# One decoder layer step: feed-forward, windowed attention, state-space scan, memory attention

A Trainium2 kernel in Tile, and a series of changes to it. Each change is traced through the code, then its result is given.

The kernel runs one decoder layer over 1056 tokens, 1024 prompt and 32 sample, held feature-major and cut into three parts of 352 columns that are taken in `ORDER`. Wide matmuls run as three passes over high and low halves (`PASSES`) and accumulate in PSUM banks, which ScalarE and VectorE evacuate. Windowed attention works on blocks of 128 queries: `scores` writes a softmax tile into a rotating buffer of `sts`, and `combine` transposes it, multiplies by the values and overwrites the queries in `qT`. Preparation work is a generator, `prep`, whose steps `filler()` slips between the matmuls of `down`. Tagged tiles with a fixed number of slots hold most on-chip data, and semaphores derived from the traced reads and writes order the engines.

## The inputs

The reference program's inputs, by name, type and shape:

~~~text
x_prompt: float32 [1, 1024, 1024]
x_sample: float32 [8, 4, 1024]
state_ssm_re: float32 [8, 32, 64]
state_ssm_im: float32 [8, 32, 64]
cache_swa_k: float32 [8, 128, 2, 64]
cache_swa_v: float32 [8, 128, 2, 64]
cache_mem_k: float32 [8, 256, 4, 256]
cache_mem_v: float32 [8, 256, 4, 256]
mem_prompt: float32 [1, 256, 1024]
ffn1_pre_g: float32 [1024]
ffn1_w_gate: float32 [1024, 2816]
ffn1_w_up: float32 [1024, 2816]
ffn1_w_down: float32 [2816, 1024]
ffn1_post_g: float32 [1024]
mix_pre_g: float32 [1024]
w_in: float32 [1024, 1280]
ssm_a_re: float32 [32, 64]
ssm_a_im: float32 [32, 64]
ssm_log_step: float32 [32]
ssm_b_re: float32 [32, 64, 16]
ssm_b_im: float32 [32, 64, 16]
ssm_c_re: float32 [32, 16, 64]
ssm_c_im: float32 [32, 16, 64]
ssm_d: float32 [512]
ssm_w_glu: float32 [512, 512]
ssm_b_glu: float32 [512]
attn_sinks: float32 [8]
ssm_out_g: float32 [512]
attn_out_g: float32 [512]
w_out: float32 [1024, 1024]
mix_post_g: float32 [1024]
mem_norm_g: float32 [1024]
w_mem_q: float32 [1024, 1024]
w_mem_k: float32 [1024, 1024]
w_mem_v: float32 [1024, 1024]
w_mem_o: float32 [1024, 1024]
xa_pre_g: float32 [1024]
xa_post_g: float32 [1024]
ffn2_pre_g: float32 [1024]
ffn2_w_gate: float32 [1024, 2816]
ffn2_w_up: float32 [1024, 2816]
ffn2_w_down: float32 [2816, 1024]
ffn2_post_g: float32 [1024]
~~~

## The kernel

This version passes the check below. Parts that the changes do not touch are left out, as marked.

~~~python
import math
import concourse.bass as bass
import concourse.tile as tile
from concourse import mybir
F32 = mybir.dt.float32
F32R = mybir.dt.float32r
I32 = mybir.dt.int32
AF = mybir.ActivationFunctionType
ALU = mybir.AluOpType
AX = mybir.AxisListType
PSUM = bass.MemoryType.PSUM
NT = 352
NP = 1024
NTOK = 1056
NH = 22
EPS = 1e-6
ORDER = (2, 0, 1)
P_ATT, P_SSM, P_U, P_GLU, P_MEM = 0, 10000, 20000, 25000, 30000
MAGIC = 12582912.0
PASSES = ((0, 0), (0, 1), (1, 0))
F_A = (0, 0, 1, 1)
G_FFN1_PRE, G_FFN1_POST, G_MIX_PRE, G_MIX_POST, G_XA_PRE, G_XA_POST, G_FFN2_PRE, G_FFN2_POST, G_MEM, G_CAT = range(10)
SP_W, SP_WS, SP_M, SP_C, SP_CS, SP_COS, SP_SIN, SP_N = 0, 64, 192, 320, 464, 592, 720, 848
def decoder_step(tc, a, o):
    nc = tc.nc
    v, sc, gp, pe, sy = nc.vector, nc.scalar, nc.gpsimd, nc.tensor, nc.sync
    def pool(name, side):
        return tc.alloc_tile_pool(name=name, bufs=1, side=side, reuse_waits="tile")
# ... lines 29 to 31 left out
    pbase = tc.alloc_tile_pool(name="pbase", bufs=1, space=PSUM)
    ps = [tc.alloc_tile_pool(name="psum", bufs=1, space=PSUM)]
# ... lines 34 to 36 left out
    def X(t, shape=(128, 8, NT), dtype=F32R):
        return xp[0].tile(list(shape), dtype, name=f"X{t}", tag=f"X{t}", bufs=2)
    def R(tag, shape, bufs=1, dtype=F32, p=None):
        return (p or rp[0]).tile(list(shape), dtype, name=tag, tag=tag, bufs=bufs)
    def K(i):
        return kp_.tile([128, 2816], F32, name=f"K{i}", tag=f"K{i}", bufs=1)
    def K8(i):
        return K(i).rearrange("p (k n) -> p k n", n=NT)
    def Q(n=NT):
        return sm.tile([128, NT], F32, name="q", tag="q", bufs=3)[:, :n]
    def S(n=NT):
        return sm.tile([128, NT], F32, name="sq", tag="sq", bufs=2)[:, :n]
    def tiny(w=8, tag="ti", bufs=12):
        return sm.tile([128, 8], F32, name=tag, tag=tag, bufs=bufs)[:, :w]
    turn = [ps[0]] * 6
    def bank():
        turn.append(turn.pop(0))
        return turn[-1].tile([128, 512], F32, name="mm", tag="mm", bufs=turn.count(turn[-1]))
    def pbank():
        return pbase.tile([128, 512], F32, name="px", tag="px", bufs=2)
    def wbank(tag, bufs=1):
        return ps[0].tile([128, 512], F32, name=tag, tag=tag, bufs=bufs)
    def at(base):
        tc.cur_priority = base
    def cload(p, name, shape):
        t = p.tile(shape, F32, name="c_" + name)
        sy.dma_start(t, a[name])
        return t
    def scratch(name, shape):
        return tc.dram_tile(shape, F32, name=name)
    def stage(src, raw=None, width=1024):
        if raw is None:
            raw = wp.tile([128, 1024], F32, name="raw", tag="raw", bufs=2)[:, :width]
        sy.dma_start(raw, src)
        return raw
    def loadw(src, raw=None, width=1024):
        if raw is None:
            raw = stage(src, width=width)
        w = wp.tile([128, 2, 1024], F32R, name="w", tag="w", bufs=6)[:, :, :width]
        sc.activation(w[:, 0], raw, AF.Copy)
        v.tensor_sub(w[:, 1], raw, w[:, 0].bitcast(F32))
        return w
    def mm3(p, w, col, x, k, first, last, n=NT):
        for i, (wa, xa) in enumerate(PASSES):
            pe.matmul(p, w[:, wa, col:col + 128], x[xa][:, k, :n],
                      start=first and i == 0, stop=last and i == 2)
    def total(n=NT):
        return sm.tile([128, NT], F32, name="tot", tag="tot", bufs=2)[:, :n]
    def addsq(tot, c, first, n=NT, eng=v):
        q = tot if first else S(n)
        sc.activation(q, c, AF.Square)
        if not first:
            eng.tensor_add(tot, tot, q)
    def sqsum(chunks, n=NT, eng=v):
        tot = total(n)
        for i, c in enumerate(chunks):
            addsq(tot, c, i == 0, n, eng)
        return tot
    def rsqrt(ms, y, t):
        v.tensor_scalar(y.bitcast(I32), ms.bitcast(I32), -0.5, float(0x5F1FFFF9), op0=ALU.mult, op1=ALU.add)
        v.scalar_tensor_tensor(t, y, -0.703952253, y, op0=ALU.mult, op1=ALU.mult)
        v.tensor_mul(t, t, ms)
        v.scalar_tensor_tensor(y, t, 0.703952253 * 2.38924456, y, op0=ALU.add, op1=ALU.mult)
        v.tensor_mul(t, y, y)
        v.tensor_mul(t, t, ms)
        v.tensor_scalar(ms, t, 0.375, -1.25, op0=ALU.mult, op1=ALU.add)
        v.tensor_mul(t, t, ms)
        v.scalar_tensor_tensor(y, t, 1.875, y, op0=ALU.add, op1=ALU.mult)
    def column(n):
        nb = -(-n // 128)
        w = -(-n // nb)
        return w, [min(m * w, n - w) for m in range(nb)]
    def spread_out(p, r, n):
        w, starts = column(n)
        for m, j in enumerate(starts):
            pe.matmul(p[:, 8 + j:8 + j + w], r[:w, m:m + 1].to_broadcast([w, 128]), ident[:w, :w],
                      start=True, stop=True)
        return p[:, 8:8 + n]
    def rstd(tot, n=NT, factor=1.0, tag="y", bufs=2, cols=None, p=None):
        w, starts = column(n)
        p = pbank() if p is None else p
        for m, j in enumerate(starts):
            pe.matmul(p[:w, m:m + 1], tot[:, j:j + w], ones[:, 0:1], start=True, stop=True)
        nb = len(starts)
        ms, r, t = tiny(nb), tiny(nb) if cols is None else cols, tiny(nb)
        v.tensor_scalar(ms[:w], p[:w, 0:nb], factor, EPS, op0=ALU.mult, op1=ALU.add)
        rsqrt(ms[:w], r[:w], t[:w])
        y = sm.tile([128, NT], F32, name=tag, tag=tag, bufs=bufs)[:, :n]
        sc.activation(y, spread_out(p, r, n), AF.Copy)
        return y
    def rstd_wide(tot, tag="y", bufs=2):
        p = pbank()[:, :NT]
        y = sm.tile([128, NT], F32, name=tag, tag=tag, bufs=bufs)
        pe.matmul(p, ones, tot, start=True, stop=True)
        v.tensor_scalar(tot, p, 1.0, EPS, op0=ALU.mult, op1=ALU.add)
        rsqrt(tot, y, S())
        return y
    def rstd_last(chunks):
        w, starts = column(NT)
        ps_ = [pbank(), pbank(), bank()]
        for k, c in enumerate(chunks):
            q = S()
            sc.activation(q, c, AF.Square)
            for p, j in zip(ps_, starts):
                pe.matmul(p[:w, 0:1], q[:, j:j + w], ones[:, 0:1], start=k == 0, stop=k == len(chunks) - 1)
        ms, r, t = tiny(3), tiny(3), tiny(3)
        for m, p in enumerate(ps_):
            v.tensor_scalar(ms[:w, m:m + 1], p[:w, 0:1], 1.0, EPS, op0=ALU.mult, op1=ALU.add)
        rsqrt(ms[:w], r[:w], t[:w])
        return spread_out(ps_[2], r, NT)
    def split(x, hi, lo):
        sc.activation(hi, x, AF.Copy)
        v.tensor_sub(lo, x, hi.bitcast(F32))
    def gain(i, k):
        return gains[:, i * 8 + k:i * 8 + k + 1]
    def normed(x, gi, rs, hi, lo):
        t = Q()
        v.scalar_tensor_tensor(t, x, gi, rs, op0=ALU.mult, op1=ALU.mult)
        split(t, hi, lo)
    def half(hi, lo, h, gi, k):
        sc.activation(hi[:, k], h[:, k], AF.Copy, scale=gain(gi, k))
        v.scalar_tensor_tensor(lo[:, k], h[:, k], gain(gi, k), hi[:, k].bitcast(F32),
                               op0=ALU.mult, op1=ALU.subtract)
    def halves(t, h, gi):
        hi, lo = X(t), X(t)
        for k in range(8):
            half(hi, lo, h, gi, k)
        return hi, lo
    def pre_rstd(h, eng=v):
        return rstd(sqsum([h[:, k] for k in range(8)], eng=eng), tag="rs", bufs=3)
    def prenorm(t, h, gi, wide=False):
        hi, lo, tot = X(t), X(t), total()
        for k in range(8):
            half(hi, lo, h, gi, k)
            addsq(tot, h[:, k], k == 0)
        return hi, lo, (rstd_wide if wide else rstd)(tot, tag="rs", bufs=3)
    def postnorm(y, gi, resid, wide=False, last=False):
        ch = [y[:, k] for k in range(8)]
        rs = rstd_last(ch) if last else (rstd_wide if wide else rstd)(sqsum(ch))
        for k in range(8):
            v.scalar_tensor_tensor(y[:, k], y[:, k], gain(gi, k), rs, op0=ALU.mult, op1=ALU.mult)
            v.tensor_add(y[:, k], resid(k), y[:, k])
    def hidden(bufs):
        return R("hid", [128, 2, 2, NT], bufs, F32R)
    def gate_up(x, w, out):
        pg, pu = bank(), bank()
        for p, ww in ((pg, w[0]), (pu, w[1])):
            for k in range(8):
                mm3(p[:, :NT], ww, k * 128, x, k, k == 0, k == 7)
        s = R("sg", [128, NT], 2)
        v.tensor_mul(s, pg[:, :NT], x[2])
        sc.activation(s, s, AF.Silu)
        v.tensor_mul(s, s, pu[:, :NT])
        sc.dma_start(out, s)
    def down(wd, h, y, parts, rs=None, filler=lambda: None):
        for c0, n in parts:
            p = [bank() if c < 6 else pbank() for c in range(n)]
            for k in range(0, NH, 2):
# ... lines 195 to 200 left out
                else:
                    raw = wp.tile([128, 1024], F32, name="raw", tag="raw", bufs=2)
                    for j in range(2):
                        sy.dma_start(raw[:, 512 * j:512 * j + 512], wd[k + j][:, c0 * 128:c0 * 128 + 512])
                    w = loadw(None, raw)
                    ws = [w[:, :, 0:512], w[:, :, 512:1024]]
                for j in range(2):
                    for c in range(n):
                        for q, (wa, xa) in enumerate(PASSES):
                            pe.matmul(p[c][:, :NT], ws[j][:, wa, c * 128:c * 128 + 128], hid[:, j, xa],
                                      start=k + j == 0 and q == 0, stop=k + j == NH - 1 and q == 2)
                    filler()
            for c in range(n):
                if rs is not None:
                    v.tensor_mul(y[:, c0 + c], p[c][:, :NT], rs)
                elif c % 2:
                    v.tensor_copy(y[:, c0 + c], p[c][:, :NT])
                else:
                    sc.activation(y[:, c0 + c], p[c][:, :NT], AF.Copy)
    def slot(dtype=F32R):
        return xp[0].tile([128, 4, NT], dtype, name="xq", tag="xq", bufs=8)
# ... lines 222 to 224 left out
        def halves_of(name, x, to=None):
            hi, lo = to or (slot(), slot())
            sc.activation(hi, x, AF.Copy)
            v.tensor_sub(lo, x, hi.bitcast(F32))
            ops[name] = (hi, lo)
        def both(x):
            return x[:, 0:4], x[:, 4:8]
# ... lines 232 to 244 left out
    def pair_weights(src, j, raws, free):
# ... lines 246 to 250 left out
        def halves_of(name, x):
            if not free:
                w = wp.tile([128, 2, 2, 512], F32R, name="w", tag="w", bufs=6)
                free.extend((w[:, 0], w[:, 1]))
            w = ops[name] = free.pop(0)
            sc.activation(w[:, 0], x, AF.Copy)
            v.tensor_sub(w[:, 1], x, w[:, 0].bitcast(F32))
# ... lines 258 to 269 left out
    def pair_products(w, x, out, c21):
        def product(p, a_, b_, start):
            for k in range(4):
                for i, (wa, xa) in enumerate(PASSES):
                    pe.matmul(p, w[a_][:, wa, k * 128:k * 128 + 128], x[b_][xa][:, k],
                              start=start and k == 0 and i == 0, stop=k == 3 and i == 2, skip_group_check=True)
        pa, pb, pd = (bank()[:, :NT] for _ in range(3))
        p1, u, z = R("sg", [128, NT], 2), Q(), Q()
        product(pa, "a11", "b11", True)
        sc.activation(p1, pa, AF.Copy)
        yield
# ... lines 281 to 294 left out
    def pair_gate_up(x, wg, wu, hs, home, filler=lambda: None):
        gs = K8(home).rearrange("p (i k) n -> p i k n", i=2)
        free, prev = [], None
        def raws(n):
            if n % 2:
                return [R("raw2", [128, 1024], 2) for _ in range(2)]
            return [wp.tile([128, 1024], F32, name="raw", tag="raw", bufs=2) for _ in range(2)]
        def finish(n, steps, h):
            next(steps)
            j, g = n // 2, gs[:, n // 2 % 2]
            if n % 2 == 0:
                sc.activation(g[:, 0:3], g[:, 0:3], AF.Silu)
            else:
                v.tensor_mul(h[:, 0:3], h[:, 0:3], g[:, 0:3])
                for i in range(2):
                    sc.dma_start(hs[i][:, 2 * j:2 * j + 2], h[:, 1:3] if i else h[:, 0::3])
            filler()
# ... lines 312 to 327 left out
    def norm_in_place(y, gi):
        rs = rstd_wide(sqsum([y[:, k] for k in range(8)]))
        for k in range(8):
            v.scalar_tensor_tensor(y[:, k], y[:, k], gain(gi, k), rs, op0=ALU.mult, op1=ALU.mult)
    def by_chunk(src):
        def get(k):
            x = total()
            sy.dma_start(x, src[:, k])
            return x
        return get
    gains = cload(const, "gains", [128, 88])
    r0 = wp.tile([128, 1024], F32, name="raw", tag="raw", bufs=2)
    def load_r0(i):
        sy.dma_start(r0[:, 512 * i:512 * i + 512], a["wg1"][0][:, 512 * i:512 * i + 512])
    def load_x(i, src, between=None):
        x = K8(i)
        for k in range(0, 8, 2):
            sy.dma_start(x[:, k:k + 2], src[:, k:k + 2])
            if between and k == 0:
                between()
        return x
# ... lines 349 to 354 left out
    ones = const.tile([128, 128], F32, name="ones")
    v.memset(ones, 1.0 / 1024)
    rho = const.tile([128, 32], F32, name="rho")
# ... lines 358 to 365 left out
    def memory_kv(L):
        def half():
            return wp.tile([128, 2, 1024], F32R, name="w", tag="w", bufs=6).rearrange(
                "p a (b n) -> p (a b) n", n=256)
        hi, lo = half(), half()
        tot = sm.tile([128, NT], F32, name="tot", tag="tot", bufs=2)[:, :256]
        for f in range(2):
            raw = wp.tile([128, 1024], F32, name="raw", tag="raw", bufs=2).rearrange("p (k n) -> p k n", n=256)
# ... lines 374 to 384 left out
        rc = const.tile([128, 2], F32, name="rc")
# ... lines 386 to 408 left out
    def ssm_prep():
        B = K(3)
        pos = [0]
        def take(n):
            r = B[:, pos[0]:pos[0] + n]
            pos[0] += n
            assert pos[0] <= 2816
            return r
        def tt(out, x, y, op=ALU.mult):
            v.tensor_tensor(out, x, y, op)
        def stt(out, x, s, y, op0, op1):
            v.scalar_tensor_tensor(out, x, s, y, op0=op0, op1=op1)
        def ts(out, x, s1, s2=None, op0=ALU.mult, op1=None):
            if s2 is None:
                v.tensor_scalar(out, x, s1, None, op0=op0)
            else:
                v.tensor_scalar(out, x, s1, s2, op0=op0, op1=op1)
        s1 = take(1)
        lre, lim = take(288), take(288)
        LR = lre.rearrange("p (g j) -> p g j", j=9)
        LI = lim.rearrange("p (g j) -> p g j", j=9)
        tbc, tbs = take(224), take(224)
        TBC = tbc.rearrange("p (k g) -> p k g", g=32)
        TBS = tbs.rearrange("p (k g) -> p k g", g=32)
# ... lines 433 to 449 left out
        def phase1():
# ... lines 451 to 475 left out
            S_ = [(-1) ** i / math.factorial(2 * i + 1) for i in range(8)][::-1]
            C_ = [(-1) ** i / math.factorial(2 * i) for i in range(9)][::-1]
# ... lines 478 to 540 left out
            R = s0[:, :256].rearrange("p (g b) -> p g b", b=8)
            Q = s0[:, 256:].rearrange("p (g b) -> p g b", b=8)
# ... lines 543 to 547 left out
        def double(T, tmp, k, gs, n):
            m = 1 << k
            bc, bs = (t[:, k, gs][:, None, :, None].to_broadcast([128, 2, n, m]) for t in (TBC, TBS))
            u = tmp[:, :2 * n * m].rearrange("p (z g m) -> p z g m", z=2, m=m)
            tt(T[:, :, :, m:2 * m], T[:, :, :, :m], bc)
            tt(u, T[:, :, :, :m], bs)
            tt(T[:, 0, :, m:2 * m], T[:, 0, :, m:2 * m], u[:, 1], ALU.subtract)
            tt(T[:, 1, :, m:2 * m], T[:, 1, :, m:2 * m], u[:, 0], ALU.add)
        def small_tables():
            pos[0] = base
            T = take(1024).rearrange("p (z g c) -> p z g c", z=2, c=16)
# ... lines 559 to 566 left out
        def tables(q):
            pos[0] = base
            T = take(1024).rearrange("p (z g c) -> p z g c", z=2, c=128)
# ... lines 570 to 577 left out
        def groups(q):
# ... lines 579 to 596 left out
            def j4(x, n):
                return x.rearrange("p g (j h) -> p g j h", h=16)[:, :, :n]
            for i in (0, 2):
                g = 4 * q + i
                def hb(x, n):
                    return x[:, i:i + 2][:, :, None, :].to_broadcast([128, 2, n, 16])
                def jb(x, n):
                    return x[:, g:g + 2, 0:n][:, :, :, None].to_broadcast([128, 2, n, 16])
# ... lines 605 to 626 left out
                kp = sm.tile([128, 256], F32, name="kp", tag="tot", bufs=2)
# ... lines 628 to 645 left out
    def post1(t, y, x=None):
        res = by_chunk(a["xT"][t]) if x is None else lambda k: x[:, k]
        postnorm(y, G_FFN1_POST, res)
        sc.dma_start(hd[0][t], y)
    def pre1(t, y):
        mid[t] = prenorm(t, y, G_MIX_PRE)
    def pre1_late(t, y, rs):
        mid[t] = halves(t, y, G_MIX_PRE) + (rs,)
    ta, tb, tc_ = ORDER
    h1 = [scratch(f"h1_{t}", [128, NH, NT]) for t in range(3)]
    w = wp.tile([128, 2, 1024], F32R, name="w", tag="w", bufs=6)
    for i in range(2):
        c = slice(512 * i, 512 * i + 512)
        sc.activation(w[:, 0, c], r0[:, c], AF.Copy)
        v.tensor_sub(w[:, 1, c], r0[:, c], w[:, 0, c].bitcast(F32))
# ... lines 661 to 664 left out
    def step(n=1):
        for _ in range(n):
            next(prep, None)
    for j in range(NH):
        ws = pre[2 * j:2 * j + 2] if j < 2 else (loadw(a["wg1"][j]), loadw(a["wu1"][j]))
# ... lines 670 to 677 left out
    down_steps = iter([1, 0] * 7)
    down(a["wd1"], h1[2], y, ((0, 8),), xa[2], lambda: step(next(down_steps, 0)))
    ops = pair_operands(xr[tb], xr[tc_], tc_, ta)
    seen, late = [], []
    def between():
        seen.append(1)
        if len(seen) == 12:
            post1(ta, y)
            late.append(pre_rstd(y))
        elif len(seen) > 0:
            step(2)
    pair_gate_up(ops, a["wg1"], a["wu1"], h1[:2], tb, between)
    xp[0].release()
    xp[0] = pool("x1b", "left")
    pre1_late(ta, y, late[0])
    for i, t in enumerate((tb, tc_)):
        y = K8((tc_, tb)[i])
        down(a["wd1"], h1[i], y, (((0, 8),), ((0, 4), (4, 4)))[i], filler=lambda: step(F_A[3]))
        if i:
            for _ in prep:
# ... lines 698 to 700 left out
        pre1(t, y)
    held = []
    def end():
        for p in (rp[0], kp_, xp[0], ps[0], *held, pbase, sm, wp, const):
            p.release()
    rp[0].release()
    mp = rp[0] = pool("m1", "right")
    vT = mp.tile([128, NTOK + 128], F32, name="vT")
    mask = cload(mp, "mask", [128, 256])
    sinks = cload(mp, "sinks", [128, 9])
    qT = mp.tile([128, 4, NTOK], F32, name="qT")
    k2, k0 = K(2), K(0)
    kT = k2[:, :NTOK]
    k1 = K(1)
    rts = [k[:, 2 * NTOK:].rearrange("p (i n) -> p i n", i=2) for k in (k2, k1, k0)]
    uT = [k0[:, :2 * NTOK].rearrange("p (i n) -> p i n", i=2)]
    def proj(w, t, p=None):
        p = bank() if p is None else p
        for k in range(8):
            mm3(p[:, :NT], w, k * 128, mid[t], k, k == 0, k == 7)
        return p[:, :NT]
    after = tc.cur_priority
    at(marks[1] - 30)
    wq = [loadw(a["w_in"][c]) for c in range(4, 10)]
    swap = list(range(8, 16)) + list(range(8)) + list(range(16, 32))
    def rope(x, s, rt):
        v.stream_shuffle(s, x, swap)
        v.tensor_mul(s, s, rt[:, 1])
        v.tensor_mul(x, x, rt[:, 0])
    for t, rt in zip(ORDER, rts):
        cols = slice(t * NT, (t + 1) * NT)
        sy.dma_start(rt, a["rope"][t])
        p = [bank() for _ in wq]
# ... lines 734 to 736 left out
        for c in range(4):
            v.tensor_mul(qT[:, c, cols], p[c][:, :NT], mid[t][2])
        x, s = Q(), Q()
        v.tensor_mul(x, p[4][:, :NT], mid[t][2])
        v.tensor_mul(vT[:, cols], p[5][:, :NT], mid[t][2])
        rope(x, s, rt)
        v.tensor_add(kT[:, cols], x, s)
    tc.cur_priority = max(tc.cur_priority, after)
    for t, rt in zip(ORDER, rts):
        for c in range(4):
            x, s = qT[:, c, t * NT:(t + 1) * NT], Q()
            rope(x, s, rt)
            v.tensor_add(x, x, s)
    k3 = K(3)
    uT.append(k1[:, :2 * NTOK].rearrange("p (i n) -> p i n", i=2))
    pts = [k1[:, 2 * NTOK:2 * NTOK + 512], k3[:, 2048:2560]]
    sts = [x.rearrange("p (h s) -> p h s", h=4)
           for x in (k3[:, 0:1024], k3[:, 1024:2048], k2[:, NTOK:NTOK + 1024])]
    fin = k3[:, 2560:2624].rearrange("p (q g) -> p q g", q=2)
    sc.dma_start(o["pk"], kT[:, NP - 128:NTOK])
    sc.dma_start(o["pv"], vT[:, NP - 128:NTOK])
    ps[0].release()
    ps[0] = tc.alloc_tile_pool(name="psw", bufs=1, space=PSUM)
    base = tc.cur_priority
    at(base + P_ATT)
    def softmax_tail(sct, nh, mx, sk, width):
        nm, den, es = (tiny(8, "ta", 16) for _ in range(3))
        v.tensor_scalar(nm[:, :nh], mx[:, :nh], -1.0, None, op0=ALU.mult)
        for h in range(nh):
            sc.activation(sct[:, h], sct[:, h], AF.Exp, bias=nm[:, h:h + 1], scale=1.0, accum_out=den[:, h:h + 1])
        v.tensor_add(es[:, :nh], sk, nm[:, :nh])
        sc.activation(es[:, :nh], es[:, :nh], AF.Exp)
        v.tensor_add(den[:, :nh], den[:, :nh], es[:, :nh])
        v.reciprocal(den[:, :nh], den[:, :nh])
        for h in range(nh):
            v.tensor_scalar(sct[:, h], sct[:, h], den[:, h:h + 1], None, op0=ALU.mult)
    for b in range(9):
        n = 128 if b < 8 else 32
        p = wbank("ac", 2)
        pe.transpose(p[:n, 0:128], vT[:, b * 128:b * 128 + n], ident)
        at_ = b * 128 if b < 8 else NTOK
        sc.activation(vT[:n, at_:at_ + 128], p[:n, 0:128], AF.Copy)
    def scores(b, half):
        k0, w = (b - 1) * 128, 256
        if b == 0:
            k0, w = 0, 128
        sts.append(sts.pop(0))
        st = sts[-1][:, :, :w]
        mx = tiny(4, "ta", 16)
        qs = slice(b * 128, b * 128 + 128)
        pp = [wbank("ac", 2).rearrange("p (i s) -> p i s", i=2)[:, :, :w] for _ in range(2)]
        for i in range(2):
            c = 2 * half + i
            for g in range(2):
                r = slice(64 * g, 64 * g + 64)
                pe.matmul(pp[g][:, i], qT[r, c, qs], kT[r, k0:k0 + w], start=True, stop=True,
                          tile_position=(64 * g, 0))
        for i in range(2):
            c = 2 * half + i
            for g in range(2):
                h = 2 * c + g
                v.tensor_tensor_reduce(out=st[:, 2 * i + g], in0=pp[g][:, i], in1=mask[:, 256 - w:256], scale=0.125,
                                       scalar=sinks[:, h:h + 1], op0=ALU.add, op1=ALU.max,
                                       accum_out=mx[:, 2 * i + g:2 * i + g + 1])
        softmax_tail(st, 4, mx, sinks[:, 4 * half:4 * half + 4], w)
        return b, half, st, k0, w, qs
    def combine(b, half, st, k0, w, qs):
        po = wbank("po")
        nb = w // 128
        for kb in range(nb):
            p = wbank("ac", 2)
            for g in range(2):
                for i in range(2):
                    pe.transpose(p[:, g * 256 + i * 128:g * 256 + i * 128 + 128],
                                 st[:, 2 * i + g, kb * 128:kb * 128 + 128], ident)
            pts.append(pts.pop(0))
            pt = pts[-1]
            (sc.activation(pt, p, AF.Copy) if kb else v.tensor_copy(pt, p))
            blk = k0 // 128 + kb
            for g in range(2):
                pe.matmul(po[64 * g:64 * g + 64, :256], vT[:, blk * 128 + 64 * g:blk * 128 + 64 * g + 64],
                          pt[:, g * 256:g * 256 + 256], start=kb == 0, stop=kb == nb - 1, tile_position=(0, 64 * g))
        for i in range(2):
            sc.activation(qT[:, 2 * half + i, qs], po[:, 128 * i:128 * i + 128], AF.Copy)
    def attend(blocks):
        held = []
        for b in blocks:
            for half in range(2):
                held.append(scores(b, half))
                if len(held) == 3:
                    combine(*held.pop(0))
        for x in held:
            combine(*x)
    attend((5, 6, 7))
    mark = tc.cur_priority
    at(base + P_U)
    wu = [loadw(a["w_in"][c]) for c in range(4)]
    for t in ORDER:
        for c in range(4):
# ... lines 836 to 838 left out
    def L(tag, shape, bufs=1):
        return sp_.tile(list(shape), F32, name=tag, tag=tag, bufs=bufs)
# ... lines 841 to 843 left out
    def ssm():
        s4g = s4.rearrange("p (g b) -> p g b", b=8)
        perm = cload(sp_, "perm", [128, 128])
        us = L("us", [128, 8, 8, 16])
        gp.memset(us[:8, :, 4:8, :], 0.0)
        U, YT, YS = {}, {}, {}
        def gather(j):
            u = uT[j // 2][:, j % 2]
            ut = L("ut", [128, 8, 8, 16])
            for q in range(2):
                p = wbank("su")
                for i in range(4):
                    tau = 7 - (4 * q + i)
                    pe.transpose(p[:, i * 128:i * 128 + 128], u[:, tau:NP:8], ident)
                sc.activation(ut[:, :, 4 * q:4 * q + 4, :].rearrange("p g i h -> p i g h"),
                              p.rearrange("p (i g h) -> p i g h", i=4, h=16), AF.Copy)
            ug = U[j] = L("ug", [128, 8, 136], 2)
            for q in range(2):
                p = wbank("su")
                for i in range(4):
                    pe.transpose(p[:, i * 128:i * 128 + 128],
                                 ut[:, 4 * q + i].rearrange("p i h -> p (i h)"), ident)
                sc.activation(ug[:, 4 * q:4 * q + 4, 0:128], p.rearrange("p (g c) -> p g c", g=4), AF.Copy)
            p = wbank("su")
            for t in range(4):
                pe.transpose(p[:8, (3 - t) * 128:(3 - t) * 128 + 128], u[:, NP + t:NTOK:4], ident)
            sc.activation(us[:8, :, 0:4, :].rearrange("p g i h -> p i g h"),
                          p[:8].rearrange("p (i g h) -> p i g h", i=4, h=16), AF.Copy)
            p = wbank("su")
            for g in range(8):
                pe.transpose(p[:, g * 8:g * 8 + 8], us[:8, g].rearrange("p i h -> p (i h)"), ident[:8, :8])
            v.tensor_copy(ug[:, :, 128:136], p[:, :64].rearrange("p (g b) -> p g b", b=8))
        def advance(j, pr):
            ug, g0 = U[j], 8 * j + 2 * pr
            sp = L("sp", [128, 2, SP_N], 3)
            sy.dma_start(sp, spp[g0 // 2])
            p = wbank("sab")
            A = p[:, 0:256].rearrange("p (i c) -> p i c", c=128)
            Bq = p[:, 256:512].rearrange("p (i c) -> p i c", c=128)
            x, y, z = (L(n, [128, 2, 128]) for n in ("zx", "zy", "z"))
            zz = [L(f"zz{i}", [128, 2, 129], 2) for i in range(2)]
            for i in range(2):
                u = ug[:, 2 * pr + i, 0:128]
                pe.matmul(A[:, i], sp[:, i, SP_W:SP_W + 128], u, start=True, stop=True)
                pe.matmul(Bq[:, i], sp[:, i, SP_WS:SP_WS + 128], u, start=True, stop=True)
            v.tensor_mul(x, A, sp[:, :, SP_COS:SP_COS + 128])
            v.tensor_mul(y, Bq, sp[:, :, SP_SIN:SP_SIN + 128])
            v.tensor_add(x, x, y)
            for i in range(2):
                v.tensor_tensor_scan(z[:, i], rho[:, g0 + i:g0 + i + 1].to_broadcast([128, 128]), x[:, i],
                                     0.0, op0=ALU.mult, op1=ALU.add)
            for q, f in zip(zz, (SP_COS, SP_SIN)):
                v.memset(q[:, :, 0], 0.0)
                v.tensor_mul(q[:, :, 1:129], z, sp[:, :, f:f + 128])
            return j, pr, sp, zz
        def emit(j, pr, sp, zz):
            ug, g0 = U[j], 8 * j + 2 * pr
            if pr == 0:
                YT[j] = L("yt", [128, 8, 8, 16])
                YS[j] = L("ys", [8, 4, 8, 16])
            py = wbank("sy")
            for i in range(2):
                g = g0 + i
                ub = ug[:, 2 * pr + i, 128:136]
                pe.matmul(py[:, 384 + 8 * i:392 + 8 * i], sp[:, i, SP_W:SP_W + 128], ub, start=True, stop=True)
                ys = py[:8, 256 + 64 * i:320 + 64 * i]
                pe.matmul(ys, ub, sp[:, i, SP_M + 64:SP_M + 128], start=True, stop=False)
                pe.matmul(ys, s0[:, g * 8:g * 8 + 8], sp[:, i, SP_C + 16:SP_C + 80], start=False, stop=True)
                Y = py[:, i * 128:i * 128 + 128]
                pe.matmul(Y, ug[:, 2 * pr + i, 0:128], sp[:, i, SP_M:SP_M + 128], start=True, stop=False)
                pe.matmul(Y, zz[0][:, i, 0:128], sp[:, i, SP_C + 16:SP_C + 144], start=False, stop=False)
                pe.matmul(Y, zz[1][:, i, 0:128], sp[:, i, SP_CS:SP_CS + 128], start=False, stop=True)
            gs = slice(2 * pr, 2 * pr + 2)
            sc.activation(YT[j][:, :, gs, :].rearrange("p t g h -> p g t h"),
                          py[:, :256].rearrange("p (g t h) -> p g t h", g=2, h=16), AF.Copy)
            sc.activation(YS[j][:, :, gs, :].rearrange("p t g h -> p g t h"),
                          py[:8, 256:384].rearrange("p (g t h) -> p g t h", g=2, h=16), AF.Copy)
            v.tensor_add(s4g[:, g0:g0 + 2], s4g[:, g0:g0 + 2], py[:, 384:400].rearrange("p (g b) -> p g b", b=8))
            for q in range(2):
                v.tensor_copy(fin[:, q, g0:g0 + 2], zz[q][:, :, 128])
        def spread(j):
            u = uT[j // 2][:, j % 2]
            d = gains[:, 80 + j:81 + j]
            p = wbank("su")
            for t in range(4):
                pe.transpose(p[:, t * 8:t * 8 + 8], YS[j][:, t].rearrange("p k h -> p (k h)"), ident[:8, :8])
            uu = u[:, NP:NTOK].rearrange("p (b t) -> p t b", t=4)
            v.scalar_tensor_tensor(uu, uu, d, p[:, :32].rearrange("p (t b) -> p t b", t=4), op0=ALU.mult, op1=ALU.add)
            for q in range(2):
                p = wbank("su")
                for i in range(4):
                    pe.transpose(p[:, i * 128:i * 128 + 128],
                                 YT[j][:, 4 * q + i].rearrange("p g h -> p (g h)"), ident)
                uu = u[:, 0:NP].rearrange("p (c t) -> p t c", t=8)[:, 4 * q:4 * q + 4]
                v.scalar_tensor_tensor(uu, uu, d, p.rearrange("p (t c) -> p t c", t=4), op0=ALU.mult, op1=ALU.add)
        pairs = [(j, pr) for j in range(4) for pr in range(4)]
        gather(0)
        held = advance(0, 0)
        for n, (j, pr) in enumerate(pairs):
            if pr == 2 and j < 3:
                gather(j + 1)
            now = advance(*pairs[n + 1]) if n < 15 else None
            emit(*held)
            held = now
            if pr == 3:
                spread(j)
                if j == 1:
                    sc.activation(uT[0], uT[0], AF.Gelu_apprx_tanh)
        p = wbank("su")
        pe.matmul(p[:, :32], ident, fin[:, 0], start=True, stop=False)
        pe.matmul(p[:, :32], perm, fin[:, 1], start=False, stop=True)
        fo = L("z", [128, 32])
        v.tensor_copy(fo, p[:, :32])
# ... lines 957 to 968 left out
    def swa_sample():
        qb = L("qb", [128, 8, 32])
        gp.memset(qb, 0.0)
        kn = L("kn", [128, 32])
        for g in range(2):
            r = slice(64 * g, 64 * g + 64)
            for c in range(4):
                gp.tensor_copy(qb[r, :, 16 * g + 4 * c:16 * g + 4 * c + 4],
                               qT[r, c, NP:NTOK].rearrange("p (b t) -> p b t", t=4))
            gp.tensor_copy(kn[r], kT[r, NP:NTOK])
        p = wbank("ac", 2)
        ps_ = p[:, :320].rearrange("p (f s) -> p f s", f=2)
        for b in range(8):
            r = slice(32 * (b % 4), 32 * (b % 4) + 32)
            pe.matmul(ps_[r, b // 4, 0:128], qb[:, b], kc[:, b], start=True, stop=True,
                      tile_position=(0, 32 * (b % 4)))
        for b in range(8):
            r = slice(32 * (b % 4), 32 * (b % 4) + 32)
            pe.matmul(ps_[r, b // 4, 128:160], qb[:, b], kn, start=True, stop=True,
                      tile_position=(0, 32 * (b % 4)))
        st, mx = L("sst", [128, 2, 160]), tiny(8, "ta", 16)
        for f in range(2):
            v.tensor_tensor_reduce(out=st[:, f], in0=ps_[:, f], in1=smask[:, f], scale=0.125,
                                   scalar=sinks[:, 8:9], op0=ALU.add, op1=ALU.max, accum_out=mx[:, f:f + 1])
        softmax_tail(st, 2, mx, sinks[:, 8:9].to_broadcast([128, 2]), 160)
        p1, p2 = wbank("ac", 2), wbank("po")
        for f in range(2):
            pe.transpose(p1[:, f * 128:f * 128 + 128], st[:, f, 0:128], ident)
            pe.transpose(p2[:32, f * 128:f * 128 + 128], st[:, f, 128:160], ident)
        t1, t2 = L("t1", [128, 256]), L("t2", [128, 256])
        v.tensor_copy(t1, p1[:, :256])
        v.tensor_copy(t2[:32], p2[:32, :256])
        p = wbank("ac", 2)
        for b in range(8):
            f, r4 = b // 4, 32 * (b % 4)
            r = slice(r4, r4 + 32)
            pe.matmul(p[r, f * 128:f * 128 + 128], t1[:, f * 128 + r4:f * 128 + r4 + 32], vc[:, b],
                      start=True, stop=False, tile_position=(0, r4))
            pe.matmul(p[r, f * 128:f * 128 + 128], t2[:32, f * 128 + r4:f * 128 + r4 + 32], vT[:32, NTOK:NTOK + 128],
                      start=False, stop=True, tile_position=(0, r4))
        ot = L("t1", [128, 256])
        v.tensor_copy(ot, p[:, :256])
        p = wbank("ac", 2)
        for f in range(2):
            pe.transpose(p[:, f * 128:f * 128 + 128], ot[:, f * 128:f * 128 + 128], ident)
        for f in range(2):
            for g in range(2):
                r = slice(64 * g, 64 * g + 64)
                for c in range(4):
                    v.tensor_copy(
                        qT[r, c, NP + 16 * f:NP + 16 * f + 16].rearrange("p (b t) -> p b t", t=4),
                        p[r, f * 128:f * 128 + 128].rearrange("p (b e c t) -> p b e c t", b=4, e=2, c=4)[:, :, g, c])
    arms = {}
    def arm(t):
        arms[t] = rstd(sqsum([qT[:, c, t * NT:(t + 1) * NT] for c in range(4)]), factor=2.0, tag="rs", bufs=3,
                       p=wbank("ac", 2))
    swa_sample()
    arm(2)
    attend((0, 1, 2))
    arm(0)
    attend((3, 4))
    arm(1)
    sy.dma_start(o["skc"], a["swa_kn"])
    sy.dma_start(o["svc"], a["swa_vn"])
    at(base + P_GLU)
    ps[0].release()
    ps[0] = tc.alloc_tile_pool(name="psum2", bufs=1, space=PSUM)
    pmm = ps[0]
    held.append(pmm)
    ps[0] = tc.alloc_tile_pool(name="psg", bufs=1, space=PSUM)
    turn[:] = [pmm] * 2 + [ps[0]] * 4
# ... lines 1040 to 1042 left out
    def cat(t, f):
        cols = slice(t * NT, (t + 1) * NT)
        return [qT[:, c, cols] for c in range(4)] if f else [uT[j // 2][:, j % 2, cols] for j in range(4)]
    def cat_norm(t, f, rs):
        for n, x in enumerate(cat(t, f)):
            k = 4 * f + n
            q = Q()
            v.scalar_tensor_tensor(q, x, gain(G_CAT, k), rs, op0=ALU.mult, op1=ALU.mult)
            split(q, mixed[t][0][:, k], mixed[t][1][:, k])
    for t in ORDER:
# ... lines 1053 to 1064 left out
    def glu(t):
        ch = cat(t, 0)
        for c in range(4):
            p = pbank()
            for k in range(4):
                for i, (wa, xa) in enumerate(PASSES):
                    o0 = ((c % 2) * 4 + k) * 128
                    pe.matmul(p[:, :NT], wgl[c // 2][:, wa, o0:o0 + 128], gl[t][:, 4 * xa + k],
# ... lines 1073 to 1076 left out
        mixed[t] = (X(t), X(t))
        cat_norm(t, 1, arms[t])
        return rstd(sqsum(ch), factor=2.0, p=bank())
    prev = None
    for t in ORDER:
        rs = glu(t)
        if prev:
            cat_norm(*prev)
        prev = t, 0, rs
    cat_norm(*prev)
    rp[0].release()
    rp[0] = pool("m2", "right")
    ys = [2, 3, 0, 2, 3, 2, 3, 2, 0]
    def project(src, xs, order, done, before=lambda t: None, filler=lambda: None, ks=range(8)):
        res = [loadw(src[c]) for c in range(4)]
        for t in order:
            before(t)
            y = K8(ys.pop(0))
            for c in range(8):
                w = res[c] if c < 4 else loadw(src[c])
# ... lines 1097 to 1105 left out
    def resid(src):
        def get(k):
            x = Q()
            sy.dma_start(x, src[:, k])
            return x
        return get
    xa, cx, xn = {}, {}, {}
    def after_out(t, y):
        postnorm(y, G_MIX_POST, resid(hd[0][t]), True)
        sc.dma_start(hd[1][t], y)
        xa[t] = prenorm(t, y, G_XA_PRE, True)
# ... lines 1117 to 1123 left out
    ps[0] = tc.alloc_tile_pool(name="psx", bufs=1, space=PSUM)
# ... lines 1125 to 1171 left out
        def spread(src):
            z = R("qz", [128, 1056], 2)
            gp.memset(z, 0.0)
            for h in range(4):
                v.tensor_copy(z[:, h * 256:h * 256 + 288].rearrange("p (b x) -> p b x", x=36)[:, :, 0:4],
                              src[:, h].rearrange("p (b t) -> p b t", t=4))
            return z[:, 0:1024].rearrange("p (h b c) -> p h b c", h=4, c=32)
        def sweep(p, src, z):
            for d in range(2):
                for b in range(8):
                    m = R("kv", [128, 4, 256], 2)
                    sy.dma_start(m, src[b, d])
                    for h in range(4):
                        pe.matmul(p[32 * h:32 * h + 32, 0:256], z[d][:, h, b], m[:, h],
                                  start=d == 0 and b == 0, stop=d == 1 and b == 7, tile_position=(0, 32 * h))
                    yield
# ... lines 1188 to 1215 left out
    def step():
        for g in sample:
            next(g, None)
    def after_q(t, y):
        cx[t] = (X(t), X(t))
        if t == 2:
            sample.append(mem_sample(y))
            step()
        mem_prompt(t, y)
    project(a["w_mem_q"], xa, ORDER, after_q, filler=step)
    def drain(t):
        while t == 2 and next(sample[0], 0) is None:
            pass
    def last_norm(t, y):
        postnorm(y, G_XA_POST, resid(hd[1][t]), True)
        sc.dma_start(hd[2][t], y)
        if t == 0:
            xn[t] = prenorm(t, y, G_FFN2_PRE, True)
            return
        norm_in_place(y, G_FFN2_PRE)
        xn[t] = y
    rest = []
    def after_o(t, y):
        if t == 0:
            last_norm(t, y)
        else:
            rest.append((t, y))
    project(a["w_mem_o"], cx, (0, 1, 2), after_o, drain, step)
    ps[0].release()
    ps[0] = tc.alloc_tile_pool(name="psf", bufs=1, space=PSUM)
# ... lines 1246 to 1248 left out
    def finish2(t, y, home=None):
        if home is None:
            res = by_chunk(hd[2][t])
        else:
            x = load_x(home, hd[2][t])
            res = lambda k: x[:, k]
        postnorm(y, G_FFN2_POST, res, last=t == 2)
        for k in range(0, 8, 2):
            sc.dma_start(o["yT"][t, :, k:k + 2], y[:, k:k + 2])
# ... lines 1258 to 1274 left out
def _layout(i):
# ... lines 1276 to 1278 left out
    def wl(w, m=128):
        k, n = w.shape
        return c(w.reshape(k // 128, 128, n // m, m).transpose(2, 1, 0, 3).reshape(n // m, 128, k // 128 * m))
    def vec(x):
        return x.reshape(-1, 128).T
# ... lines 1284 to 1303 left out
    def rows2(re, im):
        return np.concatenate([re, im], 0)
# ... lines 1306 to 1320 left out
    pos = np.concatenate([np.arange(1024), np.tile(2048 + np.arange(4), 8)]).astype(f)
# ... lines 1322 to 1351 left out
_OUTS = {"yT": (3, 128, 8, NT), "p_state": (128, 32), "s_state": (128, 256), "pk": (128, 160), "pv": (128, 160),
# ... lines 1353 to 1359 left out
    def new(n):
        return r[n][:, 128:].T.reshape(8, 4, 2, 64)
# ... lines 1362 to 1369 left out
def kernel(**inputs):
# ... lines 1371 to 1375 left out
    a = {n: nc.dram_tensor(n, x.shape, F32, kind="ExternalInput").ap() for n, x in arrays.items()}
    o = {n: nc.dram_tensor("o_" + n, s, F32, kind="ExternalOutput").ap() for n, s in _OUTS.items()}
# ... lines 1378 to 1382 left out
~~~

## The check

Each version is built for the chip and then run in the instruction-level simulator with its race detector on. The run must end, and the outputs must be finite and agree with the reference within bounds. A version can fail by a data race (a PSUM bank conflict among them), a semaphore race, a deadlock, NaN or inf, wrong values, a read of memory that it has not written, or a refusal by the build. The simulator fills memory that was never written with NaN and refuses most reads of bytes that still belong to an earlier tile. Tile gives a tile its slot at its first write; tiles of one tag take their slots in the order in which the code first writes them, while other ready work may be reordered; a deadlock over slots is found when the kernel is built.

## Change 1, to the kernel above

~~~diff
--- before.py
+++ after.py
@@ -784,18 +784,16 @@
         st = sts[-1][:, :, :w]
         mx = tiny(4, "ta", 16)
         qs = slice(b * 128, b * 128 + 128)
-        pp = [wbank("ac", 2).rearrange("p (i s) -> p i s", i=2)[:, :, :w] for _ in range(2)]
         for i in range(2):
             c = 2 * half + i
+            p = wbank("ac", 2)
+            pp = p[:, :2 * w].rearrange("p (g s) -> p g s", g=2)
             for g in range(2):
                 r = slice(64 * g, 64 * g + 64)
-                pe.matmul(pp[g][:, i], qT[r, c, qs], kT[r, k0:k0 + w], start=True, stop=True,
-                          tile_position=(64 * g, 0))
-        for i in range(2):
-            c = 2 * half + i
+                pe.matmul(pp[:, g], qT[r, c, qs], kT[r, k0:k0 + w], start=True, stop=True, tile_position=(64 * g, 0))
             for g in range(2):
                 h = 2 * c + g
-                v.tensor_tensor_reduce(out=st[:, 2 * i + g], in0=pp[g][:, i], in1=mask[:, 256 - w:256], scale=0.125,
+                v.tensor_tensor_reduce(out=st[:, 2 * i + g], in0=pp[:, g], in1=mask[:, 256 - w:256], scale=0.125,
                                        scalar=sinks[:, h:h + 1], op0=ALU.add, op1=ALU.max,
                                        accum_out=mx[:, 2 * i + g:2 * i + g + 1])
         softmax_tail(st, 4, mx, sinks[:, 4 * half:4 * half + 4], w)
~~~

This change makes `scores` put both heads of one `c` into one "ac" bank, with `pp[:, g]` as the column halves, where each `g` had its own bank. Two things are to be checked: whether the matmuls at tile positions (0, 0) and (64, 0) never write one PSUM bank at the same time, and whether each `tensor_tensor_reduce` reads the columns of `pp` that belong to its head.

`wbank` returns 512 fp32 columns, 2 KiB, which is one whole bank. For one `c`, both trips of the `g` loop write that bank: g = 0 with stationary rows 0 to 63 at row tile 0, g = 1 with rows 64 to 127 at row tile 64. Each stationary slice `qT[r, c, qs]` has 128 columns, so each matmul writes all 128 partitions, that is all four quadrants.

The two stand next to each other on PE with no wait between them. The Trainium skill's page on PSUM states that different row tiles must not write one bank and quadrant at the same time, and that software has to order them. Disjoint columns do not separate them. The pair already meets in `scores(5, 0)` of `attend((5, 6, 7))`, where each streams 256 columns.

At the second place, the matmul and the `tensor_tensor_reduce` for one `g` use the same view `pp[:, g]`, and `h = 2 * c + g` picks the matching sink. The columns are right, but the two PE writes race for the bank, a collision on the chip too.

Verdict: it fails with a data race.

Result: the version failed with a data race.

~~~text
PsumBankConflict: PSUM bank conflict (core 0): PE WRITE(ac_8591) and the earlier PE WRITE(ac_8591) both use PSUM bank 3, partitions 0-31, and nothing orders them: the earlier instruction is PE instruction #5064 and engine PE is only synchronized with PE instructions through #5062. PSUM collision: two Tensor Engine matmuls from different row tiles (stationary operands at SBUF partitions 0 and 64, tiling mode 64x128) write the same PSUM bank quadrant (partitions 0-127 and 0-127) without ordering. The PE array runs different row tiles of one tiling mode concurrently; on trn2 this is NRT error 1004 (PSUM_COLLISION) at 4 or more fp32 columns per matmul and silently wrong sums at 1-2 columns. Order the two with a semaphore wait, or put them on different banks. (neuron-cc's scheduler fences such pairs, in a pass concourse does not run; Tile serializes the accesses to each PSUM bank.)
[cut]
~~~

## Change 2, to the kernel above

~~~diff
--- before.py
+++ after.py
@@ -710,7 +710,7 @@
     sinks = cload(mp, "sinks", [128, 9])
     qT = mp.tile([128, 4, NTOK], F32, name="qT")
     k2, k0 = K(2), K(0)
-    kT = k2[:, :NTOK]
+    kz = k2[:, :2 * NTOK].rearrange("p (g n) -> p g n", g=2)
     k1 = K(1)
     rts = [k[:, 2 * NTOK:].rearrange("p (i n) -> p i n", i=2) for k in (k2, k1, k0)]
     uT = [k0[:, :2 * NTOK].rearrange("p (i n) -> p i n", i=2)]
@@ -722,6 +722,8 @@
     after = tc.cur_priority
     at(marks[1] - 30)
     wq = [loadw(a["w_in"][c]) for c in range(4, 10)]
+    gp.memset(kz[64:128, 0, :], 0.0)
+    gp.memset(kz[0:64, 1, :], 0.0)
     swap = list(range(8, 16)) + list(range(8)) + list(range(16, 32))
     def rope(x, s, rt):
         v.stream_shuffle(s, x, swap)
@@ -740,7 +742,8 @@
         v.tensor_mul(x, p[4][:, :NT], mid[t][2])
         v.tensor_mul(vT[:, cols], p[5][:, :NT], mid[t][2])
         rope(x, s, rt)
-        v.tensor_add(kT[:, cols], x, s)
+        v.tensor_add(kz[0:64, 0, cols], x[0:64], s[0:64])
+        v.tensor_add(kz[64:128, 1, cols], x[64:128], s[64:128])
     tc.cur_priority = max(tc.cur_priority, after)
     for t, rt in zip(ORDER, rts):
         for c in range(4):
@@ -750,10 +753,10 @@
     k3 = K(3)
     uT.append(k1[:, :2 * NTOK].rearrange("p (i n) -> p i n", i=2))
     pts = [k1[:, 2 * NTOK:2 * NTOK + 512], k3[:, 2048:2560]]
-    sts = [x.rearrange("p (h s) -> p h s", h=4)
-           for x in (k3[:, 0:1024], k3[:, 1024:2048], k2[:, NTOK:NTOK + 1024])]
+    sts = [k3[:, 1024 * i:1024 * i + 1024].rearrange("p (h s) -> p h s", h=4) for i in range(2)]
     fin = k3[:, 2560:2624].rearrange("p (q g) -> p q g", q=2)
-    sc.dma_start(o["pk"], kT[:, NP - 128:NTOK])
+    sc.dma_start(o["pk"][0:64], kz[0:64, 0, NP - 128:NTOK])
+    sc.dma_start(o["pk"][64:128], kz[64:128, 1, NP - 128:NTOK])
     sc.dma_start(o["pv"], vT[:, NP - 128:NTOK])
     ps[0].release()
     ps[0] = tc.alloc_tile_pool(name="psw", bufs=1, space=PSUM)
@@ -784,18 +787,14 @@
         st = sts[-1][:, :, :w]
         mx = tiny(4, "ta", 16)
         qs = slice(b * 128, b * 128 + 128)
-        pp = [wbank("ac", 2).rearrange("p (i s) -> p i s", i=2)[:, :, :w] for _ in range(2)]
         for i in range(2):
             c = 2 * half + i
-            for g in range(2):
-                r = slice(64 * g, 64 * g + 64)
-                pe.matmul(pp[g][:, i], qT[r, c, qs], kT[r, k0:k0 + w], start=True, stop=True,
-                          tile_position=(64 * g, 0))
-        for i in range(2):
-            c = 2 * half + i
+            p = wbank("ac", 2)
+            pp = p[:, :2 * w].rearrange("p (g s) -> p g s", g=2)
+            pe.matmul(pp, qT[:, c, qs], kz[:, :, k0:k0 + w], start=True, stop=True)
             for g in range(2):
                 h = 2 * c + g
-                v.tensor_tensor_reduce(out=st[:, 2 * i + g], in0=pp[g][:, i], in1=mask[:, 256 - w:256], scale=0.125,
+                v.tensor_tensor_reduce(out=st[:, 2 * i + g], in0=pp[:, g], in1=mask[:, 256 - w:256], scale=0.125,
                                        scalar=sinks[:, h:h + 1], op0=ALU.add, op1=ALU.max,
                                        accum_out=mx[:, 2 * i + g:2 * i + g + 1])
         softmax_tail(st, 4, mx, sinks[:, 4 * half:4 * half + 4], w)
@@ -819,14 +818,14 @@
         for i in range(2):
             sc.activation(qT[:, 2 * half + i, qs], po[:, 128 * i:128 * i + 128], AF.Copy)
     def attend(blocks):
-        held = []
+        held = None
         for b in blocks:
             for half in range(2):
-                held.append(scores(b, half))
-                if len(held) == 3:
-                    combine(*held.pop(0))
-        for x in held:
-            combine(*x)
+                now = scores(b, half)
+                if held:
+                    combine(*held)
+                held = now
+        combine(*held)
     attend((5, 6, 7))
     mark = tc.cur_priority
     at(base + P_U)
@@ -975,7 +974,7 @@
             for c in range(4):
                 gp.tensor_copy(qb[r, :, 16 * g + 4 * c:16 * g + 4 * c + 4],
                                qT[r, c, NP:NTOK].rearrange("p (b t) -> p b t", t=4))
-            gp.tensor_copy(kn[r], kT[r, NP:NTOK])
+            gp.tensor_copy(kn[r], kz[r, g, NP:NTOK])
         p = wbank("ac", 2)
         ps_ = p[:, :320].rearrange("p (f s) -> p f s", f=2)
         for b in range(8):
~~~

This change replaces `kT` with `kz`, two zero-padded planes of the keys, one per head, computes both heads' scores in one 128-row matmul, and cuts `sts` to two buffers and `attend` to one held tuple. Two things are to be checked: whether the unused half of each `kz` plane is zero before any matmul reads it, and whether `combine` reads each `st` before `scores` writes that buffer again.

`kz` covers columns 0 to 2111 of `k2`, and its `rts` view starts at 2112. The two `gp.memset` calls fill rows 64 to 127 of plane 0 and rows 0 to 63 of plane 1 over all 1056 columns. The two `v.tensor_add` lines write only the other halves, and `sts` no longer has a buffer in `k2`, so nothing overwrites the zeros. The matmul in `scores` is traced after all four writers and waits for them. Plane g then adds 64 products of head g and 64 finite queries times zero. Its 2 * 256 = 512 columns fill one bank, written by one matmul. The stores to `o["pk"]` and the copies into `kn` read written halves only.

`sts` has two buffers, so calls m and m + 2 of `scores` share one. `attend` traces `scores(m + 1)`, then `combine` of m, and only then `scores(m + 2)`. The write therefore waits for the transposes of `st`. Each `attend` ends with `combine(*held)`, so no buffer is still owed to a `combine` at the next call.

Verdict: it passes the check.

Result: the version passed the check.

## Change 3, to the kernel above

~~~diff
--- before.py
+++ after.py
@@ -750,8 +750,7 @@
     k3 = K(3)
     uT.append(k1[:, :2 * NTOK].rearrange("p (i n) -> p i n", i=2))
     pts = [k1[:, 2 * NTOK:2 * NTOK + 512], k3[:, 2048:2560]]
-    sts = [x.rearrange("p (h s) -> p h s", h=4)
-           for x in (k3[:, 0:1024], k3[:, 1024:2048], k2[:, NTOK:NTOK + 1024])]
+    sts = [k3[:, 1024 * i:1024 * i + 1024].rearrange("p (h s) -> p h s", h=4) for i in range(2)]
     fin = k3[:, 2560:2624].rearrange("p (q g) -> p q g", q=2)
     sc.dma_start(o["pk"], kT[:, NP - 128:NTOK])
     sc.dma_start(o["pv"], vT[:, NP - 128:NTOK])
@@ -818,15 +817,15 @@
                           pt[:, g * 256:g * 256 + 256], start=kb == 0, stop=kb == nb - 1, tile_position=(0, 64 * g))
         for i in range(2):
             sc.activation(qT[:, 2 * half + i, qs], po[:, 128 * i:128 * i + 128], AF.Copy)
-    def attend(blocks):
-        held = []
-        for b in blocks:
-            for half in range(2):
-                held.append(scores(b, half))
-                if len(held) == 3:
-                    combine(*held.pop(0))
-        for x in held:
-            combine(*x)
+    def attend(blocks, between=lambda n: None):
+        held = None
+        for n, (b, half) in enumerate((b, half) for b in blocks for half in range(2)):
+            now = scores(b, half)
+            if held:
+                combine(*held)
+            held = now
+            between(n)
+        combine(*held)
     attend((5, 6, 7))
     mark = tc.cur_priority
     at(base + P_U)
~~~

This change cuts `sts` to the two buffers in `k3`, makes `attend` hold one tuple instead of up to three, and gives it a `between` callback that does nothing by default. Two things are to be checked: whether `combine` has read a buffer of `sts` before `scores` rotates back to it, and whether every block and half reaches `combine` exactly once, the last included.

`sts` holds `k3[:, 0:1024]` and `k3[:, 1024:2048]`; `pts` uses `k3[:, 2048:2560]` and `fin` starts at 2560, so the views are disjoint. `sts.append(sts.pop(0))` alternates the two, so calls m and m + 2 of `scores` write one buffer. In `attend` the traced order is `scores` m, `scores` m + 1, `combine` m, `scores` m + 2. The transposes in `combine` m read `st` before the next writer of that buffer is traced, and the tracked write-after-read dependency makes that writer wait for them.

The generator expression walks the blocks and both halves in order: 6 pairs for `(5, 6, 7)`, 6 for `(0, 1, 2)`, 4 for `(3, 4)`. On trip 0 `held` is `None`, so nothing is combined. On each later trip the previous tuple is combined and replaced, which covers all pairs but the last. The closing `combine(*held)` takes the last one. The default `between` returns at once and traces nothing. All 16 pairs are combined once, each from its own buffer.

Verdict: it passes the check.

Result: the version passed the check.

## Change 4, to the kernel above

~~~diff
--- before.py
+++ after.py
@@ -819,14 +819,14 @@
         for i in range(2):
             sc.activation(qT[:, 2 * half + i, qs], po[:, 128 * i:128 * i + 128], AF.Copy)
     def attend(blocks):
-        held = []
+        held = None
         for b in blocks:
             for half in range(2):
-                held.append(scores(b, half))
-                if len(held) == 3:
-                    combine(*held.pop(0))
-        for x in held:
-            combine(*x)
+                now = scores(b, half)
+                if held:
+                    combine(*held)
+                held = now
+        combine(*held)
     attend((5, 6, 7))
     mark = tc.cur_priority
     at(base + P_U)
~~~

This change makes `attend` hold one result of `scores` and combine it after the next call, where up to three were held, and leaves the three buffers of `sts` as they are. Two things are to be checked: whether each `st` stays intact from its `scores` until its `combine`, and whether every block and half is combined exactly once, the last one included.

`sts` keeps three buffers: two in `k3`, below column 2048, and `k2[:, NTOK:NTOK + 1024]`, columns 1056 to 2079, which clears `kT` (below 1056). `sts.append(sts.pop(0))` brings a buffer back after three calls, so `scores` m + 3 is the next writer of the buffer of `scores` m. The traced order is `scores` m, `scores` m + 1, `combine` m, `scores` m + 2. The transposes of `st` thus stand two `scores` calls ahead of the next write to that buffer, which waits for them. Each "ac" bank that `scores` takes is read out by its own `tensor_tensor_reduce` calls, so no bank waits on a later `combine`.

`held` starts as `None`, so the first trip combines nothing. Every later trip combines the previous tuple and then replaces it with `now`. For `(5, 6, 7)` that makes 6 calls of `scores` and 5 of `combine` inside the loops, and the closing `combine(*held)` is the sixth. `(0, 1, 2)` gives 5 + 1, `(3, 4)` gives 3 + 1. All 16 pairs are combined once each.

Verdict: it passes the check.

Result: the version passed the check.

## Change 5, on top of change 2

~~~diff
--- before.py
+++ after.py
@@ -818,14 +818,14 @@
         for i in range(2):
             sc.activation(qT[:, 2 * half + i, qs], po[:, 128 * i:128 * i + 128], AF.Copy)
     def attend(blocks):
-        held = None
+        held = []
         for b in blocks:
             for half in range(2):
-                now = scores(b, half)
-                if held:
-                    combine(*held)
-                held = now
-        combine(*held)
+                held.append(scores(b, half))
+                if len(held) == 3:
+                    combine(*held.pop(0))
+        for x in held:
+            combine(*x)
     attend((5, 6, 7))
     mark = tc.cur_priority
     at(base + P_U)
~~~

This change makes `attend` keep a list `held` that is combined from the front once it has three entries, and leaves the two buffers of `sts` as they are. Two things are to be checked: whether the closing loop combines the remaining entries of `held` once each, and whether the `st` in every entry still holds its own scores when `combine` transposes it.

In `attend((5, 6, 7))` six tuples are appended, and one is popped from the front whenever the length reaches 3, which happens on calls 3 to 6. Two tuples remain, and `for x in held:` combines each once. Every pair is combined exactly once.

`sts` has two buffers, and each tuple carries a view, not a copy. Call `scores(5, 0)` takes `k3[:, 0:1024]`, `scores(5, 1)` takes `k3[:, 1024:2048]`, and `scores(6, 0)` takes `k3[:, 0:1024]` again. Only after that third call does `combine` run for (5, 0). Its `pe.transpose` reads `st` after the reduces and `softmax_tail` of (6, 0) have filled it, and the tracked dependencies enforce just that order.

So (5, 0) is combined with the probabilities of (6, 0), (5, 1) with those of (6, 1), (6, 0) with (7, 0) and (6, 1) with (7, 1). Only the two tuples left at the end are right. `(0, 1, 2)` loses four pairs in the same way and `(3, 4)` two. Every byte is defined and ordered, so nothing is refused, and 10 of 16 prompt results are wrong.

Verdict: it gives wrong values.

Result: the version gave wrong values.

~~~text
output 0 (1, 1024, 1024): relative error 1.042e+00 (under 2e-2 is asked for); farthest at (0, 685, 324): -139.3929901123047 for 323.1607971191406
output 1 (8, 4, 1024): relative error 1.175e-05 (under 2e-2 is asked for); farthest at (0, 2, 799): -17.535259246826172 for -17.544767379760742
output 2 (1, 32, 64): relative error 1.418e-06 (under 2e-2 is asked for); farthest at (0, 28, 5): -0.38146480917930603 for -0.3814656436443329
output 3 (1, 32, 64): relative error 1.393e-06 (under 2e-2 is asked for); farthest at (0, 30, 8): 0.4692618250846863 for 0.4692608416080475
output 4 (1, 128, 2, 64): relative error 1.314e-06 (under 2e-2 is asked for); farthest at (0, 121, 1, 11): -7.234119415283203 for -7.234084129333496
[cut]
~~~
